# A change to a kernel

A Trainium2 kernel in Tile. Each change is traced through the code before it is run; then its result is given, and at the end why.

## The inputs

From the reference program:

~~~python
D_MODEL = 1024
BATCH = 1
SEQ = 256
DEPTH = 1
DEC_BATCH = 8
DEC_SEQ = 4
PAST_LEN = 2048
PAGE_SIZE = 128
N_META = 16
D_MIX = D_MODEL
NORM_EPS = 1e-6
GLA_WIDTH = D_MIX // 2
GLA_HEADS = 4
GLA_QK = GLA_WIDTH // 2
GLA_DK = GLA_QK // GLA_HEADS
GLA_DV = GLA_WIDTH // GLA_HEADS
GLA_GATE_RANK = 16
GLA_GATE_NORM = 16.0
GLA_CHUNK = 64
GLA_COLS = 2 * GLA_QK + 2 * GLA_WIDTH + GLA_GATE_RANK
RWKV_WIDTH = D_MIX - GLA_WIDTH
RWKV_HEAD = 64
RWKV_HEADS = RWKV_WIDTH // RWKV_HEAD
RWKV_DECAY_RANK = 64
RWKV_AAA_RANK = 64
RWKV_GATE_RANK = 128
RWKV_DECAY_SCALE = 0.606531
RWKV_GN_EPS = 64e-5
RWKV_COLS = 3 * RWKV_WIDTH + RWKV_DECAY_RANK + RWKV_AAA_RANK + RWKV_GATE_RANK
IN_COLS = GLA_COLS + RWKV_COLS
N_GROUPS = 4
EXPERTS_PER_GROUP = 8
N_EXPERTS = N_GROUPS * EXPERTS_PER_GROUP
TOP_K_INNER = 2
D_EXPERT = 512
kernel_name = 'hymba_gla_rwkv7_hmoe_step'
F32 = jnp.float32
~~~

The reference program's inputs, by name, type and shape:

~~~text
x_prompt: float32 [1, 256, 1024]
x_sample: float32 [8, 4, 1024]
state_gla: float32 [1, 8, 4, 64, 128]
state_rwkv: float32 [1, 8, 8, 64, 64]
state_shift: float32 [1, 8, 1792]
meta_tokens: float32 [16, 1024]
norm_mix: float32 [1, 1024]
w_in: float32 [1, 1024, 3344]
gla_gate_w2: float32 [1, 16, 256]
gla_gate_b: float32 [1, 256]
gla_norm: float32 [1, 128]
rwkv_mu: float32 [1, 1792]
rwkv_w0: float32 [1, 512]
rwkv_w2: float32 [1, 64, 512]
rwkv_a0: float32 [1, 512]
rwkv_a2: float32 [1, 64, 512]
rwkv_g2: float32 [1, 128, 512]
rwkv_kk: float32 [1, 512]
rwkv_ka: float32 [1, 512]
rwkv_rk: float32 [1, 8, 64]
rwkv_ln_w: float32 [1, 512]
rwkv_ln_b: float32 [1, 512]
w_out: float32 [1, 1024, 1024]
norm_ffn: float32 [1, 1024]
router_group_w: float32 [1, 1024, 4]
router_group_b: float32 [1, 4]
router_expert_w: float32 [1, 4, 1024, 8]
router_expert_b: float32 [1, 4, 8]
moe_w1: float32 [1, 32, 1024, 512]
moe_w3: float32 [1, 32, 1024, 512]
moe_w2: float32 [1, 32, 512, 1024]
norm_final: float32 [1024]
~~~

## The kernel

This version passes the check below. Parts that the changes do not touch are left out, as marked.

~~~python
from contextlib import ExitStack
import numpy as np
import concourse.bass as bass
import concourse.tile as tile
from concourse import mybir
from concourse.bass import ds
from concourse._compat import with_exitstack
F32 = mybir.dt.float32
F32R = mybir.dt.float32r
U8 = mybir.dt.uint8
BF16 = mybir.dt.bfloat16
AF = mybir.ActivationFunctionType
ALU = mybir.AluOpType
PSUM = bass.MemoryType.PSUM
P = 128
D = 1024
KT = D // P
NP = 272
NS = 8
LS = 4
T = NP + NS * LS
TP = 320
NCH = 5
NE = 32
FE = 512
CAP = 64
SET, MOST = 4, 4
DYN = NE - SET
UNITS = [range(e, e + 4) for e in (0, *range(SET + MOST, NE, 4))] + [range(e, e + 2) for e in range(SET, SET + MOST, 2)]
FOURS = len(UNITS) - MOST // 2
GROUPS = [range(0, 1), range(1, 3), range(3, 7), range(7, 9)]
PACE = {1: (3, 3, 2), 4: (1, 2, 1), 5: (1, 2, 1)}
GN = 16.0
DECAY = 0.606531
_PRM = {}
# ... lines 36 to 40 left out
NPRM = _off
_CST = {}
_off = 0
for _n, _w in (("ident", 128), ("bones", 128), ("sm", 128), ("smt", 128), ("seg", 9)):
    _CST[_n] = (_off, _off + _w)
    _off += _w
NCST = _off
NLEV = 6
LEVELS = (16, 8, 4, 2, 1, 0)
def _segments():
    return np.array([0] * 16 + [1 + i // LS for i in range(NS * LS)])
def _constants():
    c = np.zeros((P, NCST), np.float32)
    def put(name, a):
        lo, hi = _CST[name]
        c[: a.shape[0], lo:hi] = a
    put("ident", np.eye(P))
    blk = np.arange(P) // 64
    put("bones", (blk[:, None] == blk[None, :]).astype(np.float32))
# ... lines 60 to 65 left out
    same = (seg[:, None] == seg[None, :]) & (seg[:, None] >= 0)
    put("smt", (m & same[s, t]).astype(np.float32))
    sg = (seg[np.arange(P) % 64][:, None] == np.arange(9)[None, :]).astype(np.float32)
    put("seg", sg)
    lev = np.zeros((P, 2, NLEV, 32), np.float32)
    j = np.arange(32)[:, None]
    i = np.arange(32)[None, :]
    for n, mm in enumerate(LEVELS):
        if mm:
            ok = (j // (2 * mm) == i // (2 * mm)) & (j % (2 * mm) < mm) & (i % (2 * mm) >= mm)
        else:
            ok = j == i
        for q in range(4):
            lev[32 * q:32 * q + 32, 0, n] = ok
        for q in range(2):
            a, b = seg[32 * q + np.arange(32)][:, None], seg[32 * q + np.arange(32)][None, :]
            lev[32 * q:32 * q + 32, 1, n] = ok & (a == b) & (a >= 0)
    ns = {}
    starts = [NP + LS * b for b in range(NS)]
    for name, first in (("nsr", [0, 64, 128, 192, 256]), ("nsg", [0, 128, 256])):
        n = np.ones(T, np.float32)
        n[first + starts] = 0
        ns[name] = np.broadcast_to(n, (P, T))
    rt = np.zeros((P, 128 + CAP + 12), np.float32)
    rt[:, 0:128] = np.arange(P)[:, None] < np.arange(P)[None, :]
    rt[:, 128:128 + CAP] = np.arange(CAP) + 1
    rt[:, 128 + CAP:] = [4, 3, 2, 1, 8, 7, 6, 5, 4, 3, 2, 1]
    return dict(cst=c, lev=lev, rt=rt, **ns)
RANK = {'decay': 0.82, 'level': 0.67, 'square': 0.1, 'norm': -0.32, 'clear': 1.55, 'units': -0.06, 'lora': 1.59, 'g2': 0.38, 'key': -0.54, 'receptance': 0.65, 'value': -0.29, 'scores': 1.72, 'inverse': -0.29, 'values': -0.76, 'keys': 1.67, 'sample_sides': -0.35, 'merge': -0.74, 'chain': 2.51, 'gates': -0.63, 'qk': -0.82, 'levels': 1.7, 'gla_values': 1.7, 'gla_gates': 1.29, 'head_norms': -0.91, 'tail_norms': 0.44, 'rwkv_samples': 2.32, 'rwkv_state': 0.69, 'gla_states': 2.02, 'gla_out': 4.49, 'gla_tail': 1.89, 'gla_samples': 2.51, 'project': 2.03, 'osplit': 2.69, 'wsplit': 4.94, 'oproj': -1.24, 'oproj1': -0.3, 'tokens1': -0.27, 'tokens': -0.27, 'weights': 1.66, 'router': -0.37, 'gather': 1.6, 'pair': 0.42, 'wload': 0.73, 'logits': 5.01, 'squares': -0.91, 'end': 2.71, 'group': 1.46, 'room': 0.57, 'sum': -0.49, 'shares': 1.88, 'back': 6.34, 'final': 6.23}
class Flow:
    NEAR = dict(T=0.096, V=0.123, S=0.19, G=0.224, D=0.5)
    def __init__(self):
        self.clock = dict.fromkeys("TVSGD", 0.0)
        self.jobs, self.queues, self.current = [], {}, None
        self.done = {}
        self.filler, self.passed = None, 0
        self.writes, self.reads, self.before, self.rings, self.open = {}, {}, {}, {}, {}
        self.held, self.given, self.slots, self.columns = {}, set(), {}, {}
        self.lags = {}
        self.free, self.freed = {}, 0
    def start(self, job, lag=0.0):
        self.jobs.append(job)
        self.jobs.sort(key=lambda j: self.lags.get(j, lag))
        self.queues[job], self.held[job], self.lags[job] = [], set(), lag
    def mark(self, name):
        self.queues[self.current].append(name)
    def after(self, *names):
        while not all(n in self.done for n in names):
            yield
    def tile(self, pool, shape, dt, tag=None, name=None, bufs=1):
        t = pool.tile(shape, dt, tag=tag or name, name=name, bufs=bufs)
        ring = self.rings.setdefault((id(pool), tag or name), [])
        if len(ring) >= bufs:
            self.before[t.tensor.name] = ring[-bufs]
        ring.append(t.tensor.name)
        if self.current is not None:
            self.held[self.current].add(t.tensor.name)
            self.open[t.tensor.name] = 1
        return t
    def take(self, make, tag, count, least=1):
        slots = self.slots.setdefault(tag, [None] * count)
        while True:
            free = [i for i, name in enumerate(slots) if not self.open.get(name)]
            if len(free) >= least:
                break
            yield
        i = min(free, key=lambda i: self.last(slots[i]))
        t = make(f"{tag}{i}")
        slots[i] = t.tensor.name
        return t
    def last(self, name):
        return max([0.0] + [r[4] for table in (self.writes, self.reads) for r in table.get(name, ())])
    def get(self, group):
        free = self.free.setdefault(group, [])
        while not free:
            yield
        return free.pop(0)
    def put(self, group, *room):
        self.queues[self.current].append([group, room])
    def give(self, t):
        self.held[self.current].remove(t.tensor.name)
        self.given.add(t.tensor.name)
    def release(self, *tiles):
        for t in tiles:
            for holds in (self.held[self.current], self.given):
                if t.tensor.name in holds:
                    holds.remove(t.tensor.name)
                    self.open[t.tensor.name] -= 1
    @staticmethod
    def box(ap):
        step, n = ap.ap[0]
        p = ap.offset // step if step else 0
        f = ap.offset % step if step else ap.offset
        span = sum(s * (c - 1) for s, c in list(ap.ap)[1:])
        return p, p + n, f, f + span + 1
    def ready(self, table, ap, engine):
        p0, p1, f0, f1 = self.box(ap)
        t = 0.0
        for a0, a1, b0, b1, when, by in table.get(ap.tensor.name, ()):
            if a0 < p1 and p0 < a1 and b0 < f1 and f0 < b1 and not (by == engine == "T"):
                t = max(t, when)
        return t
    def earliest(self, item, lag=0.0):
        engine, _, _, outs, ins, _ = item
# ... lines 170 to 181 left out
    def add(self, item):
        for ap in item[3] + item[4]:
            self.open[ap.tensor.name] = self.open.get(ap.tensor.name, 0) + 1
        if self.current is None:
            self.issue(item, self.earliest(item) or 0.0)
        else:
            self.queues[self.current].append(item)
    def issue(self, item, t):
        engine, price, late, outs, ins, call = item
# ... lines 191 to 195 left out
        self.clock[engine] = t + price
        end = t + price + late
        for table, aps, when in ((self.writes, outs, end), (self.reads, ins, end - late)):
            for ap in aps:
                r = table.setdefault(ap.tensor.name, [])
# ... lines 201 to 205 left out
    def step(self):
        heads, known = [], len(self.done) + self.freed
        for job in list(self.jobs):
            q = self.queues[job]
            while True:
                while q and not isinstance(q[0], tuple):
                    if isinstance(q[0], str):
                        self.done[q.pop(0)] = True
                    else:
                        group, room = q.pop(0)
                        self.free.setdefault(group, []).extend(room)
                        self.freed += 1
                if q:
# ... lines 219 to 221 left out
                self.current = None
                if over and not q:
                    self.jobs.remove(job)
                    for name in self.held.pop(job):
# ... lines 226 to 234 left out
        if heads:
            first = min(heads)
            engine = self.queues[first[3]][0][0]
            best = min((h for h in heads if self.queues[h[3]][0][0] == engine and h[0] <= first[0] + self.NEAR[engine]),
                       key=lambda h: h[1:3])
        if best is None:
            assert len(self.done) + self.freed > known, "no job can go on"
# ... lines 242 to 250 left out
    def run_until(self, *names):
        while not all(n in self.done for n in names):
            self.step()
class Engine:
    LATE = dict(T=0.213, V=0.2, S=0.35, G=0.214, D=2.0)
    def __init__(self, flow, engine, key):
        self.flow, self.engine, self.key = flow, engine, key
    def price(self, name, out, args):
# ... lines 259 to 279 left out
        def call(*args, **kw):
            aps = [a for a in list(args) + list(kw.values()) if isinstance(a, bass.AP)]
            if not aps:
                return method(*args, **kw)
            out = aps[0]
            outs = [out] + ([kw["accum_out"]] if "accum_out" in kw else [])
            ins = [a for a in aps if not any(a is o for o in outs)]
            key = self.key
            self.flow.add((key, self.price(name, out, args), self.LATE[key], outs, ins,
                           lambda: method(*args, **kw)))
        return call
@with_exitstack
def tile_step(ctx: ExitStack, tc: tile.TileContext, io):
    nc = tc.nc
    flow = Flow()
    V, S, G, PE, SP = (Engine(flow, e, k) for e, k in (
        (nc.vector, "V"), (nc.scalar, "S"), (nc.gpsimd, "G"), (nc.tensor, "T"), (nc.sync, "D")))
    start, mark, after, run_until = flow.start, flow.mark, flow.after, flow.run_until
    ctx.enter_context(tc.manual_schedule())
    def pool(stack, name, side):
        return stack.enter_context(tc.tile_pool(name=name, bufs=1, side=side, reuse_waits="tile"))
    keep = pool(ctx, "keep", "left")
    ps = ctx.enter_context(tc.tile_pool(name="ps", bufs=1, space=PSUM))
# ... lines 303 to 306 left out
    gl = pool(st_gl, "gl", "right")
    def room(tag):
        return ar if tag in ("a0", "a1", "a2", "a4", "a5", "s2", "s5") else rw
    def t10(slot, name, shape):
        return flow.tile(room(f"a{slot}"), shape, F32, tag=f"a{slot}", name=name, bufs=1)
    def t5(slot, name, shape):
        return flow.tile(room(f"s{slot}"), shape, F32, tag=f"s{slot}", name=name, bufs=1)
    def t1(name, least=1):
        return flow.take(lambda tag: flow.tile(rw, [P, TP], F32, tag=tag, name=name), "t1", 11, least)
    def bank(name, least=1):
        return flow.take(lambda tag: flow.tile(ps, [P, 512], F32, tag=tag, name=name), "b", 8, least)
    S.preload_act_table_set("natural_log_exp_and_others")
    one = keep.tile([P, 1], F32, name="one")
    V.memset(one, 1.0)
    def sigmoid(out, in_, scale=-1.0, bias=0.0):
        S.activation(out, in_, AF.Exp, scale=scale, bias=bias)
        S.activation(out, out, AF.Ln, bias=one[0:out.shape[0]])
        S.activation(out, out, AF.Exp, scale=-1.0)
    prm = keep.tile([P, NPRM], F32, name="prm")
    cst = keep.tile([P, NCST], F32, name="cst")
    xT = t10(0, "xT", [P, KT, T])
    pieces = {}
    def load_win(n):
        pieces[n] = flow.tile(ip, [P, 1024], F32, tag="win", name=f"win{n}", bufs=3)
        SP.dma_start(pieces[n], io["win"][n])
# ... lines 332 to 338 left out
    shT = flow.tile(ip, [P, 14, NS], F32, name="shT")
# ... lines 340 to 344 left out
    nsr = flow.tile(ip, [P, T], F32, name="nsr")
    SP.dma_start(nsr, io["nsr"])
    nsg = flow.tile(gl, [P, T], F32, name="nsg")
    SP.dma_start(nsg, io["nsg"])
    g2w = flow.tile(gl, [P, 256], F32, name="g2w")
    SP.dma_start(g2w, io["g2w"])
    def pr(name, j):
        lo = _PRM[name][0]
        return prm[:, lo + j:lo + j + 1]
    def cs(name):
        lo, hi = _CST[name]
        return cst[:, lo:hi]
    ident, bones = cs("ident"), cs("bones")
    def parts(tiles, src, eng):
        hi, lo = tiles
        S.copy(hi, src)
        eng.tensor_tensor(lo, src, hi.bitcast(F32), ALU.subtract)
        return hi, lo
    units, res = {}, {}
    def job_units():
        ring = []
        for n in range(27):
# ... lines 367 to 371 left out
            for i in range(2):
                if n < 13 and n % 2:
                    if n > 1:
                        yield from after(f"p{n - 2}_{i}")
                    if i == 0:
                        tag = f"a{n // 2 % 2 ^ 1}"
                        units[n] = flow.tile(room(tag), [P, 2, 1024], F32R, tag=tag, name=f"u{n}", bufs=1)
                    u = [units[n][:, z, i * 512:(i + 1) * 512] for z in range(2)]
                else:
                    yield from after(*ring[-3:-2])
                    ring.append(f"p{n}_{i}")
                    u = [flow.tile(ip, [P, 512], F32R, tag=t, name=f"{t}{n}_{i}", bufs=3) for t in ("uh", "ul")]
# ... lines 384 to 415 left out
    def inv_sqrt(out, in_, scale, eps, tmp):
        V.tensor_scalar(tmp, in_, scale, eps, op0=ALU.mult, op1=ALU.add)
        S.activation(tmp, tmp, AF.Ln)
        S.activation(out, tmp, AF.Exp, scale=-0.5)
    ones = keep.tile([P, P], F32, name="ones")
    V.memset(ones, 1.0)
    xh = flow.tile(ip, [P, KT, T], F32R, name="xh")
    xl = flow.tile(ip, [P, KT, T], F32R, name="xl")
    squares, rstd = [], []
    def job_square(q):
# ... lines 426 to 429 left out
        sq = squares[q // 2][:, q % 2]
# ... lines 431 to 438 left out
        if q == 3:
            rstdB = flow.tile(ip, [P, T], F32, name="rstdB")
# ... lines 441 to 444 left out
    def job_norm(k):
        S.activation(xh[:, k, :], xT[:, k, :], AF.Copy, scale=pr("nmix", k))
        V.scalar_tensor_tensor(xl[:, k, :], xT[:, k, :], pr("nmix", k), xh[:, k, :].bitcast(F32), op0=ALU.mult, op1=ALU.subtract)
        mark(f"x{k}")
        yield
    hp_ = flow.tile(ip, [P, 26], F32, name="hprm")
# ... lines 451 to 456 left out
    shout = flow.tile(rw, [P, 14, 9], F32, name="shout")
    def shifted(j, out):
        yield from after(f"in{j}", "shT", "rstd")
        o = res[f"in{j}"]
        V.tensor_tensor(out, o[:, :T], rstd[1], ALU.mult)
        flow.release(o)
        b = yield from t1(f"prev{j}")
        G.memset(b[:, 0:1], 0.0)
        S.activation(b[:, 1:T], out[:, 0:T - 1], AF.Copy, scale=pr("mu", j))
        S.copy(shout[:, j, :], out[:, NP - 1:T:LS])
        G.tensor_copy(b[:, NP:T:LS], shT[:, j, :])
        V.scalar_tensor_tensor(out, out, hp_[:, 12 + j:13 + j], b[:, :T], op0=ALU.mult, op1=ALU.add)
        flow.release(b)
    bones64 = flow.tile(rw, [P, P], F32, name="bones64")
    AR = t10(2, "AR", [P, 4, 2, TP])
    BK = t10(3, "BK", [P, 4, NCH, 2, 64])
    WL = flow.tile(rw, [P, 4, NCH], F32, name="WL")
    WLs = flow.tile(rw, [P, 4, NS], F32, name="WLs")
    late = {}
    def chunks(a):
        return a.rearrange("p (c t) -> p c t", c=NCH)
    def job_lora():
# ... lines 479 to 482 left out
        wa = flow.tile(ip, [P, T], F32, name="wa")
# ... lines 484 to 502 left out
    def job_g2():
        yield from after("lora3", "in9")
        g2 = flow.tile(ip, [P, T], F32, tag="wa", name="g2")
        yield from shifted(9, g2)
        sigmoid(g2, g2)
        late["g2"] = g2
        mark("g2")
# ... lines 510 to 515 left out
        V.tensor_tensor_scan(cum, nsr, sw, 0.0, op0=ALU.mult, op1=ALU.add)
# ... lines 517 to 519 left out
        S.activation(exc, exc, AF.Exp, scale=-DECAY)
        S.activation(win, cum, AF.Exp, scale=-DECAY)
        S.activation(cum, cum, AF.Exp, scale=DECAY)
# ... lines 523 to 532 left out
        sq = sqf[:, :T]
        S.activation(sq, kx, AF.Square, scale=pr("kk", p))
# ... lines 535 to 540 left out
        S.activation(sq, sq, AF.Exp, scale=-0.5)
# ... lines 542 to 546 left out
        S.activation(ta, ta, AF.Identity, scale=pr("ka", p), bias=hp_[:, 8 + p:9 + p])
# ... lines 548 to 556 left out
    def job_receptance(p):
# ... lines 558 to 562 left out
        bl = flow.tile(rw, [P, P], F32, tag="bl", name=f"bl{p}", bufs=1)
# ... lines 564 to 573 left out
    def job_value(p):
        yield from after("lora0")
        vx = late["vT"][:, p, :T]
        yield from shifted(10 + p, vx)
        mark(f"val{p}")
        yield from after(f"bon{p}", "g2")
        o = yield from bank(f"ps_g{p}")
        PE.matmul(o[:, :T], lw[:, 1, p * P:(p + 1) * P], late["g2"], start=True, stop=True)
        yield
        G.tensor_tensor(late["bon"][:, p, :], late["bon"][:, p, :], vx, ALU.mult)
        S.copy(late["gate"][:, p, :], o[:, :T])
        mark(f"gate{p}")
    sm, smt = cs("sm"), cs("smt")
    def score(o, p, q, c):
        r = slice(64 * q, 64 * q + 64)
        rhs = AR[r, p, :, 64 * c:64 * c + 64]
        PE.matmul(o, BK[r, p, c, :, :].rearrange("p a t -> p (a t)"), rhs, start=True, stop=True)
# ... lines 591 to 625 left out
    def halves(q):
        return slice(64 * q, 64 * q + 64), slice(64 * (1 - q), 64 * (1 - q) + 64)
# ... lines 628 to 673 left out
    def job_inverse():
# ... lines 675 to 696 left out
        ZZ = late["ZZ"] = t5(2, "ZZ", [P, 20, 64])
# ... lines 698 to 707 left out
        late.update(T1=T1, Zd=Zd)
# ... lines 709 to 737 left out
    SPt = flow.tile(rw, [P, 4, 2, 64], F32, name="SPt")
# ... lines 739 to 757 left out
    def pairs(a):
        return a.rearrange("p (x i) -> p x i", x=4)
    def job_chain():
        yield from after("values", "keys", "inv0", "inverse")
        Sc, ZZ, UVa, BKa, GVa = (late[n] for n in ("Sc", "ZZ", "UV", "BKa", "GV"))
        YT = late["YT"] = t5(0, "YT", [P, 4, TP])
        state = None
        for c in range(NCH):
# ... lines 766 to 826 left out
            if c < 4:
                if state is not None:
                    flow.release(state)
                state = flow.tile(rw, [P, 4, 64], F32, tag="state", name=f"state{c}", bufs=2)
# ... lines 831 to 847 left out
        yc, sq = (yield from t1(f"yc{p}")), (yield from t1(f"ysq{p}"))
# ... lines 849 to 865 left out
        def four(t):
            return t[:, 0:4 * n].rearrange("p (x t) -> p x t", x=4)
        def wide(name):
            lo = _PRM[name][0]
            return prm[:, lo:lo + 4].unsqueeze(2).to_broadcast([P, 4, n])
        PE.matmul(four(o), bones64, YT[:, :, w], start=True, stop=True)
        yield
        yc, sq = (yield from t1("yct")), (yield from t1("ysqt"))
# ... lines 874 to 945 left out
    qT = flow.tile(gl, [P, 2, TP], F32, name="qT")
    kT = flow.tile(gl, [P, 2, TP], F32, name="kT")
    bT = flow.tile(gl, [P, 2, TP], F32, name="bT")
    Vt = flow.tile(ip, [P, 3, 512], F32, name="Vt")
    sg = flow.tile(gl, [P, 4, T], F32, name="sg")
    levt = flow.tile(gl, [P, 2, NLEV, 32], U8, name="levt")
    def g1(name):
        return flow.take(lambda tag: flow.tile(gl, [P, T], F32, tag=tag, name=name), "g1", 3)
# ... lines 954 to 972 left out
    def job_qk(j, out, by, name):
        yield from after(f"in{j}")
        V.scalar_tensor_tensor(out, res[f"in{j}"][:, :T], by, rstd[1], op0=ALU.mult, op1=ALU.mult)
        flow.release(res[f"in{j}"])
        mark(name)
# ... lines 978 to 992 left out
    def job_gla_gates():
        for h in range(4):
            yield from after(f"in{23 + h}")
            z = yield from g1(f"gg{h}")
            V.tensor_tensor(z, res[f"in{23 + h}"][:, :T], rstd[1], ALU.mult)
            flow.release(res[f"in{23 + h}"])
            sigmoid(sg[:, h, :], z)
            G.tensor_tensor(sg[:, h, :], z, sg[:, h, :], ALU.mult)
            flow.release(z)
            mark(f"gg{h}")
    AT = flow.tile(ip, [P, 2, 2, 2, P], F32, name="AT")
    ATt = flow.tile(gl, [P, 2, 2, 48], F32, name="ATt")
    acc = flow.tile(gl, [P, 2, 4, 32], F32, name="acc")
    accT = flow.tile(gl, [48, 2, 2, 32], F32, name="accT")
    def job_clear():
        yield from after("x7")
        for t in (qT, kT):
            G.memset(t[:, :, T:TP], 0.0)
        G.memset(Vt[:, 2, :], 0.0)
        for t in (AT, ATt, acc, accT):
            G.memset(t, 0.0)
        G.tensor_copy(levt, levf)
        mark("clear")
    ISC = 1.0 / GN
# ... lines 1017 to 1020 left out
        def hv(t):
            return t[:, 0:n].rearrange("p (n h m) -> p n h m", h=2, m=m)
# ... lines 1023 to 1089 left out
    ALL = (64, 32, 16, 8, 4, 2, 1, 0)
# ... lines 1091 to 1103 left out
    sgl = flow.tile(gl, [P, 2, NS, P], F32, name="sgl")
    ket = flow.tile(gl, [P, 3, 256], F32, name="ket")
    dl = flow.tile(gl, [P, 2, 11], F32, name="dl")
# ... lines 1107 to 1113 left out
        S.activation(dl, dl, AF.Exp, scale=ISC)
# ... lines 1115 to 1164 left out
    onesd = flow.tile(gl, [P, P], F32, name="onesd")
    V.memset(onesd, 1.0 / P)
    qs = flow.tile(gl, [P, 2, 2, 48], F32, name="qs")
    def gla_norm(o, sq, gates, heads, times, eng):
        S.activation(sq, o, AF.Square)
        yield
# ... lines 1171 to 1181 left out
    def job_gla_out(q):
# ... lines 1183 to 1192 left out
        sq = flow.tile(gl, [P, 512], F32, name="osq")
        yield from gla_norm(o, sq, sg[:, q:4:2, 0:256], slice(q, 4, 2), slice(0, 256), V)
        mark(f"gla{q}")
    def job_gla_tail():
        yield from after("AT", "gso")
        o = (yield from bank("ps_ot", 2))[:, 0:192]
        ov = o.rearrange("p (h t) -> p h t", h=4)
        for h in range(4):
            PE.matmul(ov[:, h, :], Vt[:, 2, h * P:(h + 1) * P], ATt[:, h % 2, h // 2, :], start=True, stop=True)
        so = late["gso"]
        V.tensor_tensor(so, so, o, ALU.add)
        yield from after(*[f"gg{h}" for h in range(4)])
        sq = (yield from t1("osqt"))[:, 0:192]
        yield from gla_norm(so, sq, sg[:, :, 256:T], slice(0, 4), slice(256, T), G)
        mark("glat")
# ... lines 1208 to 1289 left out
    flow.filler = job_project(range(1, 27))
    start(flow.filler, RANK["project"])
    run_until("projected1", *[f"{n}{p}" for n in ("gate", "val", "rec", "key") for p in range(4)])
    SPN = 3
    NA = 3
    rows = [P, P, T - 2 * P]
    wouts, oTs, spare = {}, [], []
    def xr(j):
        return late["xr"][:, j]
    def lasting(pool, shape, dt, tag, name, bufs=1):
        t = flow.tile(pool, shape, dt, tag=tag, name=name, bufs=bufs)
        flow.give(t)
        return t
    def whole(t):
        return t[:, 0:FE], t[:, FE:D], t
    def job_room_gl():
        yield from after("AT", "gst", "gso")
        for tag in ("qT", "kT", "bT"):
            spare.append(lasting(gl, [P, FE], F32, tag, f"room_{tag}"))
            flow.put("half", spare[-1])
# ... lines 1310 to 1323 left out
    def room_x(tag):
        t = lasting(ip, [P, KT, T], F32, tag, f"room_{tag}").rearrange("p a b -> p (a b)")
        flow.put("w", whole(t[:, 0:D]), whole(t[:, D:2 * D]))
    def job_room_scores():
        yield from after("glo0", "glo1")
        flow.put("half", *whole(lasting(ip, [P, D], F32, "AT", "room_AT"))[0:2])
    def job_room_values():
        yield from after("vm")
        t = lasting(ip, [P, D + FE], F32, "Vt", "room_Vt")
        flow.put("w", whole(t[:, 0:D]))
        flow.put("half", t[:, D:])
    def job_room_chunks():
        flat = [late[n].rearrange("p c q x i -> p (c q x i)") for n in ("UV", "BKa")] + \
            [t.rearrange("p c x i -> p (c x i)") for t in late["Sc"]]
        for i in range(2):
            yield from after(f"Y{2 * i + 1}")
            flow.put("w", *[whole(t[:, i * D:(i + 1) * D]) for t in flat])
        yield from after("chain")
        flow.put("half", *[t[:, 2 * D:] for t in flat[2:]])
        yield from after("uvs")
        flow.put("half", *[t[:, 2 * D:] for t in flat[:2]])
    def job_room_chain():
        yield from after("chain", "oT")
        t = lasting(ar, [P, 2 * D + FE], F32, "a2", "room_a2")
        flow.put("w", whole(t[:, 0:D]), whole(t[:, D:2 * D]))
        flow.put("half", t[:, 2 * D:])
        oTs.extend(lasting(ar, [P, 4, T], F32R, tag, f"oT{tag}") for tag in ("s2", "s5"))
        mark("oTs")
    def job_wload():
        for n in range(2 * KT):
            wouts[n] = yield from flow.get("half")
            SP.dma_start(wouts[n], io["wout"][n])
            mark(f"wload{n}")
    def job_osplit(k):
        yield from after("oTs", f"rwkv{k}", "rwkvt")
        parts((oTs[0][:, k], oTs[1][:, k]), late["oT"][:, k], V if k % 2 else G)
        mark(f"o{k}")
    def job_wsplit():
        for n in range(2 * KT):
            yield from after(f"wload{n}", *([f"pj{n - 3}"] if n >= 3 else ["projected1"]))
            u = [flow.tile(ip, [P, FE], F32R, tag=t, name=f"wout_{t}{n}", bufs=3) for t in ("uh", "ul")]
            units["o", n] = parts(u, wouts[n], V)
            mark(f"wo{n}")
            if n < 3 or not any(wouts[n] is t for t in spare):
                flow.put("half", wouts[n])
            else:
                mark(f"left{sum(wouts[i] is t for i in range(3, n + 1) for t in spare)}")
            flow.release(*u)
            yield
    def job_oproj(part):
        for n in range(part * KT, part * KT + KT):
            j = n % KT
            yield from after(f"wo{n}", *([] if n >= KT else ["gla0", "gla1", "glat"]))
            o = yield from bank(f"ps_op{n}")
            hi, lo = units["o", n]
            for k in range(4):
                if n >= KT:
                    yield from after(f"o{k}")
                x = [t[:, k] for t in (oTs if n >= KT else late["oG"])]
                for i, (w, a) in enumerate(((hi, 0), (hi, 1), (lo, 0))):
                    PE.matmul(o[:, :T], w[:, k * P:(k + 1) * P], x[a], start=(k + i == 0), stop=(k == 3 and i == 2))
            mark(f"pj{n}")
            yield from after("xr")
            V.tensor_tensor(xr(j), o[:, :T], xr(j), ALU.add)
            flow.release(o)
            if n >= KT:
                mark(f"hT{j}")
    weights = {}
    early = [(x, m, 3) for m in ("w1", "w3") for x in (0, 1)]
    def load_piece(t, m, x, i, number=None):
        src = io[m][x, i] if number is None else io[m][ds(number, 1), i].rearrange("o p f -> p (o f)")
        if len(t) == 3:
            SP.dma_start(t[2], src)
        else:
            for z in range(2):
                SP.dma_start(t[z], src[:, z * FE:(z + 1) * FE])
        mark(f"{m}_{x}_{i}")
    def job_weights():
# ... lines 1402 to 1406 left out
        for p, m in order:
            for i in range(4):
                for x in UNITS[p]:
                    if (x, m, i) in early:
                        continue
                    t = weights[m, x, i] = yield from flow.get("w")
                    if x >= SET and x not in numbers:
                        yield from after("numbers")
                        numbers[x] = nc.values_load(number[0:1, x - SET:x - SET + 1], engines=[mybir.EngineType.SP],
                                                    min_val=SET, max_val=NE - 1, skip_runtime_bounds_check_because=
                                                    "a sum with one term, out of the numbers of the experts")
                    load_piece(t, m, x, i, numbers.get(x))
    start(job_room_gl(), RANK["room"])
    start(job_room_in(), RANK["room"])
    start(job_room_chunks(), RANK["room"])
    start(job_room_chain(), RANK["room"])
    start(job_room_scores(), RANK["room"])
    start(job_room_values(), RANK["room"])
    start(job_wload(), RANK["wload"])
    start(job_weights(), RANK["weights"])
    for k in range(4):
        start(job_osplit(k), RANK["osplit"])
    start(job_wsplit(), RANK["wsplit"])
    for i in range(2):
        start(job_oproj(i), RANK[("oproj", "oproj1")[i]])
    run_until("rwkv_states", "gla_states", *[f"o{k}" for k in range(4)], "left3")
    st_rw.close()
    st_gl.close()
    moe = pool(ctx, "moe", "left")
    wk = pool(ctx, "wk", "right")
    hl = [[flow.tile(moe, [P, D], F32R, name=f"hl{i}{a}") for a in range(NA)] for i in range(2)]
    rtc = flow.tile(moe, [P, P + CAP + 12], F32, name="rtc")
    S.dma_start(rtc, io["rt"])
    tri, iota, first4, first8 = (rtc[:, a:b] for a, b in ((0, P), (P, P + CAP), (P + CAP, P + CAP + 4), (P + CAP + 4, P + CAP + 12)))
    comb = flow.tile(moe, [P, NA, NE], F32, name="comb")
    pos = flow.tile(moe, [P, NA, NE], F32, name="pos")
    resid = flow.tile(moe, [P, NA, NE], F32, name="resid")
    flag = flow.tile(moe, [P, 1], mybir.dt.int32, name="flag")
    pcomb = flow.tile(moe, [P, NA, NE], F32, name="pcomb")
    ppos = flow.tile(moe, [P, NA, NE], F32, name="ppos")
    number = flow.tile(moe, [P, DYN], mybir.dt.int32, name="number")
    rstd = flow.tile(moe, [P, NA, 1], F32, name="rstd")
    xgs, rooms = {}, {}
    shares = flow.tile(moe, [P, NA, len(UNITS), 5], F32, name="shares")
    def job_more_room():
        for m in GROUPS[0]:
            rooms["xg", m] = whole(lasting(wk, [P, D], F32, f"xg{m}", f"room_xg{m}"))
        for q, (pl, n) in enumerate(((moe, 4), (wk, 4))):
            for i in range(n):
                flow.put("w", whole(lasting(pl, [P, D], F32, f"w{i}", f"room_w{q}{i}")))
            flow.put("half", lasting(pl, [P, FE], F32, "half", f"room_half{q}"))
        yield from after(*[f"pj{n}" for n in range(2 * KT)])
        for i, tag in enumerate(("s2", "s5")):
            flow.release(oTs[i])
            flow.put("w", whole(lasting(ar, [P, D], F32, tag, f"room_o{i}")))
# ... lines 1462 to 1474 left out
        for t, (x, m, i) in zip(held, early):
            weights[m, x, i] = t
            load_piece(t, m, x, i)
        flow.put("w", hs[6:8], hs[8:10])
        yield from after("rstd2", *[f"hl{a}_1" for a in range(NA)])
        flow.release(late["xr"])
        room_x("xh")
        yield from after("w30")
        for i, (tag, t) in enumerate(ys):
            flow.release(t)
            flow.put("y", lasting(ip, [P, FE], F32R, tag, f"room_y{i}", 3))
        flow.put("s", *hs[2:6])
    start(job_more_room(), RANK["room"])
    rt = pool(st_rt, "rt", "left")
    rwn = flow.tile(rt, [P, KT, 36], F32, name="rwn")
    rbB = flow.tile(rt, [P, 36], F32, name="rbB")
    S.dma_start(rwn, io["rw"])
    S.dma_start(rbB, io["rb"].partition_broadcast(P))
    X = mybir.AxisListType.X
    trib, onesb = (flow.tile(rt, [P, P], BF16, name=n) for n in ("trib", "onesb"))
    V.tensor_copy(trib, tri)
    V.memset(onesb, 1.0)
    def r(name, w):
        return flow.tile(rt, [P, NA] + list(w), F32, name=name)
    def job_tokens(i, a):
        n, w = rows[a], slice(i * 512, (i + 1) * 512)
        yield from after(f"hT{4 * i}")
        o = yield from bank(f"ps_hp{i}{a}")
        for j in range(4):
            yield from after(f"hT{4 * i + j}")
            PE.transpose(o[:n, j * P:(j + 1) * P], xr(4 * i + j)[:, a * P:a * P + n], ident)
        yield
        S.copy(hl[0][a][:n, w], o[:n])
        if i:
            yield from after("oh0")
        V.tensor_tensor(hl[1][a][:n, w], o[:n], hl[0][a][:n, w].bitcast(F32), ALU.subtract)
        mark(f"hl{a}_{i}")
    def job_squares():
        sums = late["sums"] = flow.tile(rt, [P, T], F32, name="sums")
        flow.give(sums)
        for j in range(KT):
            yield from after(f"hT{j}")
            sq = sums if j == 0 else flow.tile(rt, [P, T], F32, tag="hsq", name=f"hsq{j}", bufs=2)
            S.activation(sq, xr(j), AF.Square)
            if j:
                V.tensor_tensor(sums, sums, sq, ALU.add)
                flow.release(sq)
            yield
        mark("sums")
    def job_logits():
        lo = _PRM["nffn"][0]
        V.tensor_tensor(rwn, rwn, prm[:, lo:lo + 8].unsqueeze(2).to_broadcast([P, KT, 36]), ALU.mult)
        ol = yield from bank("ps_rt")
        V.memset(ol[:, 0:NA * 36], 0.0)
        for j in range(KT):
            yield from after(f"hT{j}")
            for a in (0, 2, 1):
                PE.matmul(ol[:rows[a], a * 36:(a + 1) * 36], xr(j)[:, a * P:a * P + rows[a]], rwn[:, j, :],
                          start=(j + a == 0), stop=(j == KT - 1 and a == 1))
            yield
        late["ol"] = ol
        flow.give(ol)
        mark("raw")
    def job_rms():
        yield from after(f"hT{KT - 1}")
        os_ = yield from bank("ps_sq")
        V.memset(os_[:, 0:NA], 0.0)
        yield from after("sums")
        sums = late["sums"]
        for a, n in enumerate(rows):
            PE.matmul(os_[:n, a:a + 1], sums[:, a * P:a * P + n], ones[:, 0:1], start=True, stop=True)
        inv_sqrt(rstd[:, :, 0], os_[:, 0:NA], 1.0 / D, 1e-6, rstd[:, :, 0])
        mark("rstd2")
        yield from after("raw")
        ol = late["ol"]
        lg = r("lg", [36])
        V.tensor_tensor(lg, ol[:, 0:NA * 36].rearrange("p (a x) -> p a x", a=NA), rstd.to_broadcast([P, NA, 36]), ALU.mult)
        V.tensor_tensor(lg, lg, rbB.unsqueeze(1).to_broadcast([P, NA, 36]), ALU.add)
        flow.release(ol)
        late["lg"] = lg
        mark("logits")
    def top(out, vals, best, order):
        shape = list(out.shape)
        V.tensor_tensor(out, vals, best.to_broadcast(shape), ALU.is_equal)
        for _ in shape[2:]:
            order = order.unsqueeze(1)
        V.tensor_tensor(out, out, order.to_broadcast(shape), ALU.mult)
        m = r(f"m{out.tensor.name}", shape[2:-1] + [1])
        V.tensor_reduce(m, out, axis=X, op=ALU.max)
        V.tensor_tensor(out, out, m.to_broadcast(shape), ALU.is_equal)
    def by_group(a):
        return a.unsqueeze(3).to_broadcast([P, NA, 4, 8])
    def job_group():
        yield from after("logits")
        gmax, oh, gv = r("gmax", [1]), r("oh", [4]), late["lg"][:, :, 0:4]
        late.update(gmax=gmax, oh=oh)
        V.tensor_reduce(gmax, gv, axis=X, op=ALU.max)
        mark("gmax")
        top(oh, gv, gmax, first4)
        mark("group")
    def job_router():
        yield from after("logits")
        ev = late["lg"][:, :, 4:36].rearrange("p a (g e) -> p a g e", g=4)
        m1, m2 = r("m1", [4, 1]), r("m2", [4, 1])
        oh1, oh2, both = (r(n, [4, 8]) for n in ("oh1", "oh2", "both"))
        sel = flow.tile(rt, [P, NA, 4, 8], BF16, name="sel")
        late.update(m1=m1, m2=m2, oh1=oh1, oh2=oh2)
        V.tensor_reduce(m1, ev, axis=X, op=ALU.max)
# ... lines 1583 to 1586 left out
        yield
        V.scalar_tensor_tensor(both, oh1, -3e38, ev, op0=ALU.mult, op1=ALU.add)
        V.tensor_reduce(m2, both, axis=X, op=ALU.max)
        top(oh2, both, m2, first8)
        yield
        V.tensor_tensor(both, oh1, oh2, ALU.add)
        mark("tops")
        yield from after("group")
        oh = late["oh"]
        V.tensor_tensor(sel, both, by_group(oh), ALU.mult)
        mark("sel")
        selv = sel.rearrange("p a g e -> p a (g e)")
        for a in (0, 2, 1):
            n = rows[a]
            for b in range(a + 1):
                PE.matmul(o[:n, a * NE:(a + 1) * NE], (trib if b == a else onesb)[:rows[b], :n], selv[:rows[b], b],
                          start=(a == 0), stop=(a == b == 1))
        V.scalar_tensor_tensor(pos, o[:, 0:NA * NE].rearrange("p (a e) -> p a e", a=NA), 1.0, selv, op0=ALU.add, op1=ALU.mult)
        mark("pos")
        yield
        for a, n in enumerate(rows):
            PE.matmul(oc[:, 0:NE], onesb[:n], selv[:n, a], start=(a == 0), stop=(a == 2))
        mark("counts")
        yield from after("turns", "comb")
        cap, over, most = (flow.tile(rt, [P, n], F32, name=f"cap{n}") for n in (NE, NE + 1, 1))
# ... lines 1612 to 1621 left out
    def job_order():
        yield from after("counts")
        key, turn = (flow.tile(rt, [P, DYN], F32, name=n) for n in ("key", "turn"))
# ... lines 1625 to 1629 left out
        def by_row(a, n=half):
            return a.unsqueeze(2).to_broadcast([P, n, DYN])
        def by_col(a, n=half):
            return a.unsqueeze(1).to_broadcast([P, n, DYN])
        halves_ = slice(0, half), slice(half, DYN)
        V.scalar_tensor_tensor(key, late["oc"][:, SET:NE], 64.0, iota[:, 0:DYN], op0=ALU.mult, op1=ALU.subtract)
        for z in halves_:
            V.tensor_tensor(prod, by_col(key), by_row(key[:, z]), ALU.is_ge)
            V.tensor_reduce(turn[:, z], prod, axis=X, op=ALU.add)
        mark("turns")
        yield
        V.tensor_tensor(one_hot, by_col(turn, DYN), by_row(iota[:, 0:DYN], DYN), ALU.is_equal)
        for z in halves_:
            V.tensor_tensor(prod, one_hot[:, z], by_col(iota[:, 0:DYN]), ALU.mult)
            V.tensor_reduce(key[:, z], prod, axis=X, op=ALU.add)
        V.tensor_scalar_add(key, key, SET - 1.0)
        V.tensor_copy(number, key)
        mark("numbers")
        for src, dst, name in ((pos, ppos, "ppos"), (comb, pcomb, "pcomb")):
            if src is comb:
                yield from after("comb")
            for a in range(NA):
                for z in halves_:
                    V.tensor_tensor(prod, one_hot[:, z], by_col(src[:, a, SET:]), ALU.mult)
                    V.tensor_reduce(dst[:, a, SET:][:, z], prod, axis=X, op=ALU.add)
                yield
            mark(name)
        flow.put("s", ta, tb)
        G.tensor_copy(shares[:, :, 1:FOURS, 1:5], pcomb[:, :, SET + MOST:].rearrange("p a (m x) -> p a m x", x=4))
        G.tensor_copy(shares[:, :, FOURS:, 1:3], pcomb[:, :, SET:SET + MOST].rearrange("p a (m x) -> p a m x", x=2))
        mark("shares2")
        yield from after("over")
        mark("router")
    def job_shares():
        yield from after("gmax")
        gd, ptop, tmp = r("gd", [4]), r("ptop", [1]), r("tmp", [4, 8])
        G.tensor_tensor(gd, late["lg"][:, :, 0:4], late["gmax"].to_broadcast([P, NA, 4]), ALU.subtract)
        S.activation(gd, gd, AF.Exp)
        yield from after("tops", "group")
        oh, oh1, oh2 = (late[n] for n in ("oh", "oh1", "oh2"))
        e2, s2 = r("e2", [4]), r("s2", [4])
        G.tensor_tensor(e2, late["m2"][:, :, :, 0], late["m1"][:, :, :, 0], ALU.subtract)
        S.activation(e2, e2, AF.Exp)
        V.tensor_reduce(ptop, gd, axis=X, op=ALU.add)
# ... lines 1674 to 1682 left out
        mark("comb")
        G.tensor_copy(shares[:, :, 0, 1:5], comb[:, :, 0:SET])
        G.tensor_copy(shares[:, :, :, 0], rstd.to_broadcast([P, NA, len(UNITS)]))
        mark("shares")
    for i in range(2):
        for a in range(NA):
            start(job_tokens(i, a), RANK[("tokens", "tokens1")[i]] + 0.01 * a)
    start(job_logits(), RANK["logits"])
    start(job_squares(), RANK["squares"])
    start(job_rms(), RANK["squares"])
    start(job_group(), RANK["group"])
    start(job_router(), RANK["router"])
    start(job_shares(), RANK["shares"])
    start(job_order(), RANK["router"])
    PAIRS = len(UNITS)
    def slots_of(out, m, n=1):
        x, ne = UNITS[m], n * len(UNITS[m])
        c = P // len(x)
        src = (ppos if m else pos)[:, :, x[0]:x[0] + ne]
        V.tensor_tensor(out.rearrange("p a (e c) -> p a e c", c=c), src.unsqueeze(3).to_broadcast([P, NA, ne, c]),
                        iota[:, 0:c].unsqueeze(1).unsqueeze(1).to_broadcast([P, NA, ne, c]), ALU.is_equal)
    def job_slots(b):
        m0, nm = GROUPS[b][0], len(GROUPS[b])
        yield from after("ppos" if b else "pos", *([f"gat{b - 1}"] if b else []), *([f"y{m0 - 3 if b < 3 else m0 - 4}"] if b > 1 else []))
        oh = flow.tile(wk, [P, NA, nm * P], F32R, tag="oh", name=f"oh{b}", bufs=1)
# ... lines 1708 to 1733 left out
    def job_back(m):
        yield from after("shares", *([f"back{m - 1}"] if m else []), *(["shares2"] if m else []))
        oh = flow.tile(wk, [P, NA, P], F32, tag="ohp", name=f"ohp{m}", bufs=1)
        slots_of(oh, m)
        late[f"ohp{m}"] = oh
        ohT = flow.tile(wk, [P, T], F32R, tag="ohT", name=f"ohT{m}", bufs=3)
        sw = flow.tile(wk, [P, 3], F32, tag="sw", name=f"sw{m}", bufs=4)
# ... lines 1741 to 1761 left out
        V.scalar_tensor_tensor(act, h1, rs, act, op0=ALU.mult, op1=ALU.mult)
# ... lines 1763 to 1765 left out
        V.scalar_tensor_tensor(act, h3, rs, act, op0=ALU.mult, op1=ALU.mult)
# ... lines 1767 to 1771 left out
        hT = late[f"hT{m}"] = yield from flow.get("s")
# ... lines 1773 to 1788 left out
    def job_add(m):
        for a, n in enumerate(rows):
            yield from after(f"acc{a}", f"ps_sc{m}_{a}")
            for u in range(2):
                o, hv = late[f"ps_sc{m}_{u}{a}"], hp[a][u][:n]
                V.tensor_tensor(hv, hv, o[:n], ALU.add)
                flow.release(o)
                mark(f"sum{m}_{a}{u}")
                yield
    h13 = {}
    def experts():
        def given(name):
            t = yield from bank(name)
            flow.give(t)
            return t
# ... lines 1804 to 1845 left out
        def turned(m):
            yield from after(f"act{m}")
            o = late[f"ps_hT{m}"] = yield from given(f"ps_hT{m}")
            act = late[f"act{m}"]
            for j in range(4):
                PE.transpose(o[:, j * P:(j + 1) * P], act[:, j * P:(j + 1) * P], ident)
            mark(f"ps_hT{m}")
        def gather(count):
            for _ in range(count):
                if not pieces:
# ... lines 1856 to 1865 left out
                yield
        def back(m):
            if m >= PAIRS:
                return
            yield from after(f"ohp{m}")
            o = late[f"ps_ot{m}"] = yield from given(f"ps_ot{m}")
            oh = late[f"ohp{m}"]
            for a, n in enumerate(rows):
                PE.transpose(o[:, a * P:a * P + n], oh[:n, a], ident[:n, :n])
            for a, n in enumerate(rows):
                PE.matmul(o[:, T:T + 1 + len(UNITS[m])], oh[:n, a], shares[:n, a, m, 0:1 + len(UNITS[m])],
                          start=(a == 0), stop=(a == 2))
            mark(f"ps_ot{m}")
# ... lines 1879 to 1933 left out
    def job_sum(a):
        yield from after("h0")
        hp[a] = yield from flow.get("w")
        n = rows[a]
        for u in range(2):
            w = slice(u * FE, (u + 1) * FE)
            G.tensor_tensor(hp[a][u][:n], hl[0][a][:n, w].bitcast(F32), hl[1][a][:n, w].bitcast(F32), ALU.add)
        mark(f"acc{a}")
    def job_end(a, u):
        yield from after(f"sum{LAST - 1}_{a}{u}")
        n = rows[a]
        ends[a, u] = yield from bank(f"ps_end{a}{u}")
        flow.give(ends[a, u])
        PE.matmul(ends[a, u][:n], ident[:n, :n], hp[a][u][:n], start=True, stop=False)
        mark(f"end{a}{u}")
    def norm_out(src, outs, rs):
        def square(a, u):
            o, s = outs[a][u], rs[a][:rows[a], u:u + 1]
            yield from after(f"sum{LAST}_{a}{u}")
            if (a, u) == (1, 0):
                V.tensor_copy(o, src[a, u])
                V.scalar_tensor_tensor(o, o, 1.0, o, op0=ALU.mult, op1=ALU.mult, accum_out=s)
            else:
                S.activation(o, src[a, u], AF.Square, accum_out=s)
        def root(a):
            r_ = rs[a][:rows[a]]
            V.tensor_tensor(r_[:, 2:3], r_[:, 0:1], r_[:, 1:2], ALU.add)
            inv_sqrt(r_[:, 3:4], r_[:, 2:3], 1.0 / D, 1e-6, r_[:, 2:3])
        def out(a, u):
            n, o, w = rows[a], outs[a][u], slice(u * FE, (u + 1) * FE)
            if a == 2:
                S.activation(o, src[a, u], AF.Copy, scale=rs[a][:n, 3:4])
                V.tensor_tensor(o, o, late["nfB"][u][:n], ALU.mult)
            else:
                V.scalar_tensor_tensor(o, src[a, u], rs[a][:n, 3:4], late["nfB"][u][:n], op0=ALU.mult, op1=ALU.mult)
            SP.dma_start(io["o_y"][a * P:a * P + n, w], o)
# ... lines 1970 to 1995 left out
    def job_final():
        outs, rs = [], []
        for a, n in enumerate(rows):
            t = yield from flow.get("w")
            outs.append([t[u][:n] for u in range(2)])
            rs.append(flow.tile(wk, [P, 4], F32, name=f"frs{a}"))
        finals.extend((outs, rs))
        yield from after(*[f"end{a}{u}" for a in range(NA) for u in range(2)])
        yield from norm_out({k: o[:rows[k[0]]] for k, o in ends.items()}, outs, rs)
        mark("final")
# ... lines 2006 to 2086 left out
    tiles = _column_tiles()
# ... lines 2088 to 2091 left out
    def put(name, v, w=P):
        lo, hi = _PRM[name]
        prm[:, lo:hi] = v.reshape(-1, P).T
# ... lines 2095 to 2128 left out
_OUTS = {"o_y": (T, D), "o_glp": (P, 2, P), "o_rwp": (P, 4, 64), "o_sh": (P, 14, 9), "o_gls": (P, 2, NS, P),
         "o_rws": (P, 4, NS, 64)}
def kernel(**inputs):
# ... lines 2132 to 2136 left out
    io = {n: nc.dram_tensor(f"in_{n}", a.shape, mybir.dt.from_np(a.dtype), kind="ExternalInput").ap()
          for n, a in arrays.items()}
    for n, shape in _OUTS.items():
        io[n] = nc.dram_tensor(n, shape, F32, kind="ExternalOutput").ap()
# ... lines 2141 to 2157 left out
~~~

## The check

Each version is built for the chip and then run in the instruction-level simulator with its race detector on. The run must end, and the outputs must be finite and agree with the reference within bounds. A version can fail by a data race, a semaphore race, a deadlock, NaN or inf, wrong values, a read of memory that it has not written, or a refusal by the build. The simulator fills memory that was never written with NaN and refuses most reads of bytes that still belong to an earlier tile. Tile gives a tile its slot at its first write; tiles of one tag take their slots in the order in which the code first writes them, while other ready work may be reordered; a deadlock over slots is found when the kernel is built.

## Change 1, to the kernel above

~~~diff
--- before.py
+++ after.py
@@ -91,7 +91,7 @@
     rt[:, 128:128 + CAP] = np.arange(CAP) + 1
     rt[:, 128 + CAP:] = [4, 3, 2, 1, 8, 7, 6, 5, 4, 3, 2, 1]
     return dict(cst=c, lev=lev, rt=rt, **ns)
-RANK = {'decay': 0.82, 'level': 0.67, 'square': 0.1, 'norm': -0.32, 'clear': 1.55, 'units': -0.06, 'lora': 1.59, 'g2': 0.38, 'key': -0.54, 'receptance': 0.65, 'value': -0.29, 'scores': 1.72, 'inverse': -0.29, 'values': -0.76, 'keys': 1.67, 'sample_sides': -0.35, 'merge': -0.74, 'chain': 2.51, 'gates': -0.63, 'qk': -0.82, 'levels': 1.7, 'gla_values': 1.7, 'gla_gates': 1.29, 'head_norms': -0.91, 'tail_norms': 0.44, 'rwkv_samples': 2.32, 'rwkv_state': 0.69, 'gla_states': 2.02, 'gla_out': 4.49, 'gla_tail': 1.89, 'gla_samples': 2.51, 'project': 2.03, 'osplit': 2.69, 'wsplit': 4.94, 'oproj': -1.24, 'oproj1': -0.3, 'tokens1': -0.27, 'tokens': -0.27, 'weights': 1.66, 'router': -0.37, 'gather': 1.6, 'pair': 0.42, 'wload': 0.73, 'logits': 5.01, 'squares': -0.91, 'end': 2.71, 'group': 1.46, 'room': 0.57, 'sum': -0.49, 'shares': 1.88, 'back': 6.34, 'final': 6.23}
+RANK = {'decay': 0.82, 'level': 0.67, 'square': 0.1, 'norm': -0.32, 'clear': 1.55, 'units': -0.06, 'lora': 1.59, 'g2': 0.38, 'key': -0.54, 'receptance': 0.65, 'value': -0.29, 'scores': 1.72, 'inverse': -0.29, 'values': -0.76, 'keys': 1.67, 'sample_sides': -0.35, 'merge': -0.74, 'chain': 2.51, 'gates': -0.63, 'qk': -0.82, 'levels': 1.7, 'gla_values': 1.7, 'gla_gates': 1.29, 'head_norms': -0.91, 'tail_norms': 0.44, 'rwkv_samples': 2.32, 'rwkv_state': 0.69, 'gla_states': 2.02, 'gla_out': 4.49, 'gla_tail': 1.89, 'gla_samples': 2.51, 'project': 2.03, 'osplit': 2.69, 'wsplit': 4.94, 'oproj': -1.24, 'oproj1': -0.3, 'tokens1': -0.27, 'tokens': -0.27, 'weights': 1.66, 'router': -0.37, 'gather': 1.6, 'pair': 0.42, 'wload': 0.73, 'logits': -0.4, 'squares': -0.91, 'end': 2.71, 'group': 1.46, 'room': 0.57, 'sum': -0.49, 'shares': 1.88, 'back': 6.34, 'final': 6.23}
 class Flow:
     NEAR = dict(T=0.096, V=0.123, S=0.19, G=0.224, D=0.5)
     def __init__(self):
@@ -1516,33 +1516,48 @@
             yield from after(f"hT{j}")
             sq = sums if j == 0 else flow.tile(rt, [P, T], F32, tag="hsq", name=f"hsq{j}", bufs=2)
             S.activation(sq, xr(j), AF.Square)
-            if j:
+            if j == KT - 1:
+                late["last_sq"] = sq
+                flow.give(sq)
+            elif j:
                 V.tensor_tensor(sums, sums, sq, ALU.add)
                 flow.release(sq)
             yield
+            if j == KT - 2:
+                mark("sums6")
         mark("sums")
     def job_logits():
         lo = _PRM["nffn"][0]
         V.tensor_tensor(rwn, rwn, prm[:, lo:lo + 8].unsqueeze(2).to_broadcast([P, KT, 36]), ALU.mult)
-        ol = yield from bank("ps_rt")
+        by_col = yield from bank("ps_rt")
+        V.memset(by_col[:, :T], 0.0)
+        both = flow.tile(rt, [P, 36], F32, name="both36")
+        G.tensor_tensor(both, ident[:, 0:36], ident[:, 64:100], ALU.add)
+        for j in range(0, KT, 2):
+            yield from after(f"hT{j}", f"hT{j + 1}")
+            for q in range(2):
+                PE.matmul(by_col[64 * q:64 * q + 36, :T], rwn[:, j + q, :], xr(j + q), start=(j == 0), stop=(j == KT - 2))
+            yield
+        ol = yield from bank("ps_lg")
         V.memset(ol[:, 0:NA * 36], 0.0)
-        for j in range(KT):
-            yield from after(f"hT{j}")
-            for a in (0, 2, 1):
-                PE.matmul(ol[:rows[a], a * 36:(a + 1) * 36], xr(j)[:, a * P:a * P + rows[a]], rwn[:, j, :],
-                          start=(j + a == 0), stop=(j == KT - 1 and a == 1))
-            yield
+        lt = flow.tile(rt, [P, T], F32, tag="hsq", name="lt", bufs=2)
+        S.copy(lt, by_col[:, :T])
+        flow.release(by_col)
+        for a in range(NA):
+            PE.matmul(ol[:rows[a], a * 36:(a + 1) * 36], lt[:, a * P:a * P + rows[a]], both, start=True, stop=True)
         late["ol"] = ol
         flow.give(ol)
         mark("raw")
     def job_rms():
-        yield from after(f"hT{KT - 1}")
+        yield from after("sums6")
         os_ = yield from bank("ps_sq")
         V.memset(os_[:, 0:NA], 0.0)
-        yield from after("sums")
-        sums = late["sums"]
-        for a, n in enumerate(rows):
-            PE.matmul(os_[:n, a:a + 1], sums[:, a * P:a * P + n], ones[:, 0:1], start=True, stop=True)
+        for name in ("sums", "last_sq"):
+            if name == "last_sq":
+                yield from after("sums")
+            for a, n in ((0, P), (2, rows[2]), (1, P)):
+                PE.matmul(os_[:n, a:a + 1], late[name][:, a * P:a * P + n], ones[:, 0:1],
+                          start=(name == "sums" and a == 0), stop=(name == "last_sq" and a == 1))
         inv_sqrt(rstd[:, :, 0], os_[:, 0:NA], 1.0 / D, 1e-6, rstd[:, :, 0])
         mark("rstd2")
         yield from after("raw")
~~~

### Trace

1. The hunks in order.
- `RANK['logits']` goes from 5.01 to -0.4.
- `job_squares`: the square of j = 7 is no longer added to `sums`. It is stored as `late["last_sq"]` (tag `hsq`, two bufs) and given away, and `sums6` is marked after trip 6.
- `job_logits`: a new bank `by_col` (`[:, :304]`, since T = 272 + 32), a new tile `both36` [128, 36] in `rt`, pairs of matmuls to partitions 0..35 and 64..99, a second bank `ps_lg`, a tile `lt` [128, 304] under tag `hsq`, and three closing matmuls.
- `job_rms`: it waits for `sums6`, and six matmuls accumulate into `os_`.

2. Arithmetic of the logits. Trips j = 0, 2, 4, 6 run with q = 0, 1, so q = 0 sums the even k tiles and q = 1 the odd ones. `rwn[:, j + q, :]` is [128, 36] stationary and `xr(j + q)` is [128, 304] moving, so the output is 36 x 304, within one bank of 512. `both` has ones at (e, e) and (64 + e, e). Thus `lt[:, a*P:...]` transposed times `both` gives even plus odd at token row and expert column, the same sum as before. Shapes are 128, 128 and 48 token rows by 36 columns at 0, 36 and 72. The sum is right.

3. Does the second `start` in the bank wipe the first group's bits? At j = 0, q = 0 starts on partitions 0..35, which is quadrants 0 and 1; q = 1 starts on 64..99, which is quadrants 2 and 3. The Trainium skill's PSUM page states that the clear covers the bank times only the quadrants written, and that groups in different quadrants of one bank are independent. At j = 2 and j = 4 both add with bits set, and j = 6 stops both. The output at start partition 64 is a legal column tile start. The operands are F32 and not F32R: `rwn` is declared F32, and `xr` is transposed against the F32 `ident`. Two different column tiles may write one bank. Closed by `64 * q`, which separates the quadrants.

4. `S.copy(lt, by_col[:, :T])` reads all 128 partitions, while the matmuls write 72. Are 36..63 and 100..127 NaN? `V.memset(by_col[:, :T], 0.0)` writes all of them first, and clearing bits leaves data alone. So `lt` is finite everywhere, and the zero rows of `both` meet zeros. The memset, matmuls and copy are on V, T and S over one tile, so Tile adds the waits between them.

5. `both` is made by GpSimd from `ident[:, 0:36]` and `ident[:, 64:100]`, both in SBUF; `ident` is 128 wide, so the slice fits. The PE read of `both` follows through Tile's dependency on that tile. The name `by_col` is local here, apart from the function in `job_order`, and the tile name `both36` differs from `both` in `job_router`. Its growth is 144 bytes of data per partition, and no total of `rt` can be formed from the printed lines.

6. The three closing matmuls each use `start=True, stop=True` in one bank. Each start clears bits, but no column is accumulated afterwards and the data stay. `V.memset(ol[:, 0:NA * 36], 0.0)` covers rows 48..127 of block 2, which `job_rms` reads through `ol[:, 0:NA * 36]`. Good.

7. `os_`: the order is a = 0, 2, 1 with `sums`, then 0, 2, 1 with `last_sq`. Only the first matmul starts: 128 rows, so all four quadrants lose their bits. Columns 2 and 1 then find clear bits and overwrite. In the second pass column 0 adds, column 2 adds on 48 rows, and column 1 adds and stops. Each column therefore holds the sums of squares 0..6 plus square 7. Rows 48..127 of column 2 keep the memset zero, and `inv_sqrt` adds 1e-6 to it. Finite and right.

8. Can `sums` be read too early? `sums6` is marked after the `yield` of trip 6, behind that trip's add in the job's queue, so the add is issued before the mark is done. Trip 7 no longer writes `sums`. `late["last_sq"]` is set in trip 7, and `sums` is marked after its activation. `job_rms` looks up `late["last_sq"]` only after `yield from after("sums")`. Both reads are then real tile dependencies on V and S. Closed.

9. Slots of `hsq`: seven users before, hsq1..hsq7, and now `lt` too. hsq7 is given and never released in the printed lines. Can anything wait for it? `before` is set from `ring[-2]`. With the ring hsq6, hsq7, lt, `lt` waits for hsq6, which is released by `flow.release(sq)`. With hsq6, lt, hsq7, hsq7 waits for hsq6 and `lt` for hsq5. With hsq5, lt, hsq6, hsq7, hsq7 waits for `lt`, which goes when `job_logits` ends, and that job needs no square. `lt` is created after the last pair, behind hT6 and hT7, and no ninth tile exists, so nothing waits for hsq7. `sums` was already given without a release.

10. Banks: could `ps_lg` wait for ever while `by_col` is held? Suspicion: `job_tokens(1, a)` takes a bank, then waits for `oh0`, which from its name belongs to the first one-hot, built by `job_slots(0)` (its marks are left out) after `pos`, and so after the logits. Three banks are then stuck until the logits are done. Worst set in the printed lines: three of these, `by_col`, `ps_sq` and `ps_lg`, making six of eight; `job_oproj` uses and frees its own without needing the logits, and so do the tokens with i = 0. `job_rms` frees `ps_sq` at its end; `by_col` is released after the copy; `ol` is released in `job_rms`. The router's two banks come after `logits`. The count fits, subject to the left-out `experts` lines.

11. Is `xr` freed while `job_logits` still reads it? The release follows `rstd2` and every `hl{a}_1`. If `oh0` is as in step 10, those lie behind `pos`, `logits` and `raw`, so all the `xr` matmuls have been issued. The squares lie behind `sums` and `rstd2`. The new rank moves the order in which the jobs are advanced and the choice among ready heads; the marks and tile dependencies still order the data.

12. Weighing: no certain fault appears. The riskiest access is the copy of the whole `by_col` after two accumulation groups in one bank; it is closed by the full memset and by the quadrant split at 64. What remains open is bank pressure and space in lines left out. The forecast is that it passes.

Verdict before the run: it passes the check (chance of passing: 85 in 100).

### Result

The version passed the check. It also gave the right result on a Trainium2 chip.

## Why change 1 passed

A near version failed with a data race:

~~~text
PsumBankConflict: PSUM bank conflict (core 0): PE WRITE(ps_lg_3414) and the earlier PE WRITE(ps_lg_3414) both use PSUM bank 1, partitions 0-31, and nothing orders them: the earlier instruction is PE instruction #1747 and engine PE is only synchronized with PE instructions through #1742. PSUM collision: two Tensor Engine matmuls from different row tiles (stationary operands at SBUF partitions 0 and 64, tiling mode 64x128) write the same PSUM bank quadrant (partitions 0-127 and 0-127) without ordering. The PE array runs different row tiles of one tiling mode concurrently; on trn2 this is NRT error 1004 (PSUM_COLLISION) at 4 or more fp32 columns per matmul and silently wrong sums at 1-2 columns [cut]
~~~

From that version to this one (the hunks that bear on the fault; one other is left out):

~~~diff
--- before.py
+++ after.py
@@ -1526,4 +1531,7 @@
         V.tensor_tensor(rwn, rwn, prm[:, lo:lo + 8].unsqueeze(2).to_broadcast([P, KT, 36]), ALU.mult)
         by_col = yield from bank("ps_rt")
+        V.memset(by_col[:, :T], 0.0)
+        both = flow.tile(rt, [P, 36], F32, name="both36")
+        G.tensor_tensor(both, ident[:, 0:36], ident[:, 64:100], ALU.add)
         for j in range(0, KT, 2):
             yield from after(f"hT{j}", f"hT{j + 1}")
@@ -1534,24 +1542,21 @@
         V.memset(ol[:, 0:NA * 36], 0.0)
         lt = flow.tile(rt, [P, T], F32, tag="hsq", name="lt", bufs=2)
-        for q in range(2):
-            z = slice(64 * q, 64 * q + 36)
-            (S.copy, V.tensor_copy)[q](lt[z], by_col[z, :T])
+        S.copy(lt, by_col[:, :T])
         flow.release(by_col)
         for a in range(NA):
-            for q in range(2):
-                z = slice(64 * q, 64 * q + 36)
-                PE.matmul(ol[:rows[a], a * 36:(a + 1) * 36], lt[z, a * P:a * P + rows[a]], ident[z, z],
-                          start=(q == 0), stop=(q == 1))
+            PE.matmul(ol[:rows[a], a * 36:(a + 1) * 36], lt[:, a * P:a * P + rows[a]], both, start=True, stop=True)
         late["ol"] = ol
         flow.give(ol)
         mark("raw")
     def job_rms():
-        yield from after(f"hT{KT - 1}")
+        yield from after("sums6")
         os_ = yield from bank("ps_sq")
         V.memset(os_[:, 0:NA], 0.0)
-        yield from after("sums")
-        sums = late["sums"]
-        for a, n in enumerate(rows):
-            PE.matmul(os_[:n, a:a + 1], sums[:, a * P:a * P + n], ones[:, 0:1], start=True, stop=True)
+        for name in ("sums", "last_sq"):
+            if name == "last_sq":
+                yield from after("sums")
+            for a, n in ((0, P), (2, rows[2]), (1, P)):
+                PE.matmul(os_[:n, a:a + 1], late[name][:, a * P:a * P + n], ones[:, 0:1],
+                          start=(name == "sums" and a == 0), stop=(name == "last_sq" and a == 1))
         inv_sqrt(rstd[:, :, 0], os_[:, 0:NA], 1.0 / D, 1e-6, rstd[:, :, 0])
         mark("rstd2")
~~~

The easiest place to break is the last merge of the two halves of the logits into `ol`. The near version did it with two matmuls per block: `lt[z, ...]` against `ident[z, z]`, with `z` starting at partition 0 for q = 0 and at 64 for q = 1. Both wrote the same columns of `ol`.

Its message names that rule: stationary operands at SBUF partitions 0 and 64, tiling mode 64x128, one bank quadrant of `ps_lg_3414`, and PE synchronized only through #1742 while the earlier write is #1747. The pair is one matmul with q = 0 and one with q = 1, by the start partitions 0 and 64, each for an `a` of 0 or 1, since both write partitions 0-127; the message does not say whether both belong to one `a`. The Trainium skill's PSUM page states the same: different row tiles may not write one bank at once, and software must order them.

Here `PE.matmul(ol[...], lt[:, ...], both, start=True, stop=True)` contracts over all 128 partitions, so every matmul into `ol` uses the whole array height and no second row tile exists. The halves are summed by the ones in `both`.

That contraction reads partitions 36..63 and 100..127, which no matmul writes; `V.memset(by_col[:, :T], 0.0)` makes them finite. The earlier matmuls at `64 * q` share K = 128 and differ only in column tile, which the page allows in one bank.

The trace in hindsight. The forecast was right. Steps 2 and 4 decided it: one sum over 128 partitions through `both`, and the memset under the 56 unwritten partitions. The risk shown by the near version was not tested: step 6 closed the closing matmuls by `has_written` bits and the memset, and step 3 dealt only with column tiles, so the row-tile rule is missing. Step 10 rested on a guess about `oh0` and on the left-out `experts` lines, step 11 on the same guess, and step 5 left the space total open. The pass settles bank pressure, slots and space for this build.

To carry over. When partial sums at different SBUF start partitions are merged on the PE into one PSUM region, check whether the stationary operands fall in different row tiles; one contraction over all 128 partitions avoids that, provided every partition read has been written.
